# A change to a kernel

A Trainium2 kernel in raw Bass. Each change is traced through the code before it is run; then its result is given, and at the end why.

## The inputs

From the reference program:

~~~python
D_MODEL = 1024
BATCH = 1
SEQ = 256
DEPTH = 2
HEAD_DIM = 64
RWKV_DIM = 3 * D_MODEL // 8
CONV_DIM = D_MODEL // 4
ATTN_DIM = D_MODEL - RWKV_DIM - CONV_DIM
RWKV_HEADS = RWKV_DIM // HEAD_DIM
CONV_GROUPS = CONV_DIM // HEAD_DIM
ATTN_HEADS = ATTN_DIM // HEAD_DIM
DECAY_LORA = 32
ICLR_LORA = 32
VRES_LORA = 16
GATE_LORA = 64
RWKV_IN = 3 * RWKV_DIM + DECAY_LORA + ICLR_LORA + GATE_LORA
CONV_IN = 3 * CONV_DIM
ATTN_IN = 3 * ATTN_DIM
N_IN = RWKV_IN + CONV_IN + ATTN_IN
CONV_WIDTH = 3
DILATED_PATTERNS = ((128, 1), (512, 4), (2048, 16))
ATTN_BLOCK = 128
DIL_SPAN = ATTN_BLOCK * 16
ROPE_THETA = 10000.0
D_FF = 3584
N_EXPERTS = 8
TOP_K = 2
MOE_BLOCK = 128
N_DENSE = (DEPTH + 1) // 2
N_MOE = DEPTH // 2
NORM_EPS = 1e-6
GN_EPS = 64e-5
kernel_name = 'hybrid_rwkv7_shortconv_dilatedattn_moe'
~~~

The reference program's inputs, by name, type and shape:

~~~text
x: float32 [1, 256, 1024]
mix_norm: float32 [2, 1024]
w_in: float32 [2, 1024, 3200]
tshift_mu: float32 [2, 1280]
vres_w_in: float32 [1, 1024, 16]
vres_mu: float32 [1, 16]
vres_v0: float32 [1, 384]
vres_v2: float32 [1, 16, 384]
decay_w0: float32 [2, 384]
decay_w2: float32 [2, 32, 384]
iclr_a0: float32 [2, 384]
iclr_a2: float32 [2, 32, 384]
gate_g2: float32 [2, 64, 384]
k_k: float32 [2, 384]
k_a: float32 [2, 384]
r_k: float32 [2, 6, 64]
ln_x_w: float32 [2, 384]
ln_x_b: float32 [2, 384]
conv_w: float32 [2, 3, 256]
conv_out_norm: float32 [2, 4, 64]
q_norm: float32 [2, 64]
k_norm: float32 [2, 64]
attn_out_norm: float32 [2, 6, 64]
w_o: float32 [2, 1024, 1024]
ffn_norm: float32 [2, 1024]
dense_wg: float32 [1, 1024, 3584]
dense_wu: float32 [1, 1024, 3584]
dense_wd: float32 [1, 3584, 1024]
router: float32 [1, 1024, 8]
moe_wg: float32 [1, 8, 1024, 3584]
moe_wu: float32 [1, 8, 1024, 3584]
moe_wd: float32 [1, 8, 3584, 1024]
~~~

## The kernel

This version passes the check below. Parts that the changes do not touch are left out, as marked.

~~~python
from collections import namedtuple
from contextlib import ExitStack
import numpy as np
import concourse.bass as bass
from concourse import mybir
F32 = mybir.dt.float32
F32R = mybir.dt.float32r
I32 = mybir.dt.int32
U32 = mybir.dt.uint32
U8 = mybir.dt.uint8
ALU = mybir.AluOpType
ACT = mybir.ActivationFunctionType
AX = mybir.AxisListType
P = 128
D = 1024
T = 256
L = 2
# ... lines 18 to 25 left out
NE = 8
C = 64
NC = T // C
CW = 512
NJ = F // CW
HALF = KT * CW // 2
SLOTS = 6
DEEP = 12
FIRST_OVER = 4
# ... lines 35 to 41 left out
SEL_ROWS = 12
SEL_STEP = 32
SEL_GROUPS = (3, 2)
# ... lines 45 to 51 stand in the diff
PARAM_COLS = {}
_at = 0
for _name, _n in (("mix_norm", 8), ("mu", 10), ("w0", 3), ("a0", 3), ("k_k", 3), ("k_a", 3), ("r_k", 3), ("ln_w", 3),
                  ("ln_b", 3), ("conv_w", 6), ("conv_g", 2), ("q_g", 1), ("k_g", 1), ("out_g", 3), ("ffn_norm", 8),
                  ("vres_mu", 1), ("vres_v0", 3)):
# ... lines 57 to 63 stand in the diff
    def put(name, a):
        at, n = CONST_COLS[name]
        c[:a.shape[0], at:at + n] = a
# ... lines 67 to 79 left out
    seen = np.zeros((T, T))
    for window, dil in ((128, 1), (512, 4), (2048, 16)):
        seen += (q >= k) & (q - k <= window) & ((q - k) % dil == 0)
    bias = np.where(seen > 0, np.log(np.maximum(seen, 1)), -1e30)
# ... lines 84 to 89 stand in the diff
    for t in range(6):
# ... lines 91 to 103 left out
def decoder_trunk(nc, x, consts, masks, params, lora, vres_v2, w_in, w_tail, w_o, dense_wg, dense_wu, dense_wd,
                  router, gains, moe_wg, moe_wu, moe_wd, out):
    with ExitStack() as ctx:
        def sem(name):
            return ctx.enter_context(nc.semaphore(name))
        ring = ctx.enter_context(nc.sbuf_tensor("ring", [P, SLOTS, HALF], F32))
        ARENA = 26220
        arena = ctx.enter_context(nc.sbuf_tensor("arena", [P, ARENA], F32))
        mask8 = ctx.enter_context(nc.sbuf_tensor("mask8", [P, 12 * C], U8))
        EXTRA = 3072
# ... lines 114 to 121 stand in the diff
        acts_lo = ctx.enter_context(nc.sbuf_tensor("acts_lo", [P, KT * T], F32R))
        da_hi = ctx.enter_context(nc.sbuf_tensor("da_hi", [P, 4 * T], F32R))
        da_lo = ctx.enter_context(nc.sbuf_tensor("da_lo", [P, 4 * T], F32R))
        psum = ctx.enter_context(nc.psum_tensor("bank", [P, 8, 512], F32))
        bank = [psum[:, b, :] for b in range(8)]
# ... lines 127 to 132 left out
            def take(self, n):
                a = self.at
                self.at += n
                assert self.at <= self.size, (self.at, self.size)
                return self.ap[:, a:a + n]
# ... lines 138 to 146 left out
        rms, eps, gn_eps = small[:, 300:302], small[:, 302:303], small[:, 303:304]
        conv_rms = small[:, 304:312]
        x_sums, root_of = small[:, 312:314], small[:, 314:315]
# ... lines 150 to 193 left out
        moe = Region(arena[:, phase:ARENA], ARENA - phase)
# ... lines 195 to 202 left out
        yg = hT.rearrange("p k t -> p (k t)")[:, 0:D]
        token_gate = moe.take(4 * NE).rearrange("p (b e n) -> p b e n", b=2, e=NE)
        slot_gates = moe.take(2)
# ... lines 206 to 212 stand in the diff
        ahead_of = moe.take(NE * NE).rearrange("p (e f) -> p e f", e=NE)
        in_place = moe.take(NE * NE).rearrange("p (q e) -> p q e", q=NE)
# ... lines 215 to 228 left out
        def const(name, rows=P):
            at, n = CONST_COLS[name]
            return cst[0:rows, at:at + n]
# ... lines 232 to 234 left out
        def spread(ap, n):
            return ap.rearrange("p (a m) -> p a m", a=1).to_broadcast([ap.shape[0], n, ap.shape[1]])
        def stretch(ap, n):
            return ap.rearrange("p (m a) -> p m a", a=1).to_broadcast([ap.shape[0], ap.shape[1], n])
# ... lines 239 to 266 left out
        selin = const("selin").rearrange("p (t m) -> p t m", t=6)
        selout = const("selout", SEL_GROUPS[0] * SEL_STEP).rearrange("p (t m) -> p t m", t=6)
        lmask = mask8[:, :].rearrange("p (a l m) -> p a l m", a=2, l=6)
        eye = const("eye")
# ... lines 271 to 277 left out
        lo_ready = sem("lo_ready")
# ... lines 279 to 387 left out
        flag_ready = sem("flag_ready")
        rows_out = sem("rows_out")
        gain_in = sem("gain_in")
        router_set = sem("router_set")
        ht_ready = sem("ht_ready")
        hot_ready = sem("hot_ready")
        row_squared = sem("row_squared")
        pairs_done = sem("pairs_done")
        gate_ready = sem("gate_ready")
        out_set = sem("out_set")
        ga_done = sem("ga_done")
        ga_kept = sem("ga_kept")
        ga_low = sem("ga_low")
        raw_read = sem("raw_read")
        raw_kept = sem("raw_kept")
        sl_done = sem("sl_done")
        ac_ready = sem("ac_ready")
# ... lines 405 to 408 left out
        yg_kept = sem("yg_kept")
# ... lines 410 to 438 left out
        MOE0 = 2 * DENSE0 + 4 * 3 * NJ
# ... lines 440 to 453 left out
        ORDER = [("g", 0), ("u", 0)]
# ... lines 455 to 457 left out
        stream = []
# ... lines 459 to 472 left out
        slot_of, count_of, before = [], [], []
# ... lines 474 to 483 left out
        halves = {item[:4]: n for n, item in enumerate(stream)}
        EXPERT = [(kind, j, hf) for kind, j in ORDER for hf in range(2)]
        PER_E = len(EXPERT)
        FILLS = PER_E // SLOTS
        assert PER_E % SLOTS == 0
        e_slot = [(at_slot + i) % SLOTS for i in range(PER_E)]
# ... lines 490 to 500 stand in the diff
            EXPERT_B += [(kind, _j, hf) for hf in range(2) for kind in "gu"]
# ... lines 502 to 519 stand in the diff
            return slot_tile(slot).rearrange("p (k c) -> p k c", k=KT // 2)
# ... lines 521 to 531 left out
        def _(sp):
# ... lines 533 to 540 left out
            for n, (kind, l, j, hf, _) in enumerate(stream):
# ... lines 542 to 554 left out
                if n == 3:
                    sp.dma_start(mask_in, masks).then_inc(inputs_in, 16)
                    sp.dma_start(lora_w, lora.rearrange("l p n -> p l n")).then_inc(inputs_in, 16)
                    sp.dma_start(v2w[0:16, :], vres_v2).then_inc(inputs_in, 16)
                    sp.dma_start(router_w, router.rearrange("(k p) n -> p k n", p=P)).then_inc(inputs_in, 16)
            WEIGHTS = {"g": moe_wg, "u": moe_wu, "d": moe_wd}
# ... lines 561 to 596 stand in the diff
                    load_expert(0, EXPERT[i], e_slot[i])
                with sp.Fori(0, NE - 1) as e:
                    done = e * PIECES_E + 2 * base
                    for i in range(AHEAD, PER_E + AHEAD):
                        sp.wait_ge(lo_ready, done + 2 * (i - SLOTS + 1))
                        load_expert(e + i // PER_E, EXPERT[i % PER_E], e_slot[i % PER_E])
# ... lines 603 to 609 stand in the diff
        @block.gpsimd
        def _(pool):
            pool_steps = [0]
            def then(ins):
                pool_steps[0] += 1
                ins.then_inc(pool_step, 1)
                pool.wait_ge(pool_step, pool_steps[0])
# ... lines 617 to 639 left out
            for l in range(L):
# ... lines 641 to 645 left out
                pool.tensor_tensor(by_six(gram[2]), by_six(gram[2]), spread(const("incl"), 2 * HEADS),
                                   ALU.mult).then_inc(raw_masked, 1)
# ... lines 648 to 651 left out
# ... lines 652 to 679 stand in the diff
                return pe.matmul(out_, lhsT, rhs, start=start, stop=stop)
# ... lines 681 to 852 left out
                def place(b, h, c, q):
                    return bank[b + h % 2][q * C:(q + 1) * C, (c // 2 * NRT + h // 2) * C:(c // 2 * NRT + h // 2 + 1) * C]
# ... lines 855 to 1202 left out
                    def down(j, pieces=range(4)):
                        pe.wait_ge(da_low, j + 1)
                        for q in pieces:
                            pe.wait_ge(lo_ready, DENSE0 + 4 * place_of[("d", j)] + q + 1)
                            down_piece(j, q, range(KT)).then_inc(pc_free, 1)
# ... lines 1208 to 1237 left out
            mm(bank[6][:, 8:16], ones, sel[:, 0:8], False, True)
# ... lines 1239 to 1266 stand in the diff
                b = bank[(0 if kind == "g" else 2) + j % 2]
                for q in range(4):
                    pe.wait_ge(lo_ready, seen.pieces + (MOE0 + 4 * place_of[(kind, j)] + q + 1))
                    if kind == "g" and j == 0 and q % 2 == 0:
                        pe.wait_ge(ga_low, seen.low_x + (q // 2 + 1))
                    for i in range(2):
                        k = 2 * q + i
                        ks, cs = slice(k * P, (k + 1) * P), slice(i * CW, (i + 1) * CW)
                        last_ = three(b[:, :], xg_hi[:, ks], xg_lo[:, ks], w_hi[:, q, cs], w_lo[:, q, cs],
# ... lines 1276 to 1288 left out
            def down(j, seen):
                pe.wait_ge(at_low, seen.turned_kept + (j + 1))
                for q in range(4):
                    pe.wait_ge(lo_ready, seen.pieces + (MOE0 + 4 * place_of[("d", j)] + q + 1))
                    for hf in range(2):
                        last_ = down_half(j, q, hf)
                    last_.then_inc(pc_free, 1)
                    if j == NJ - 2 and q == 2:
                        turn(NJ - 1, seen)
            def full_chunks(seen):
                for j in range(1, NJ):
                    column_chunk("g", j, seen)
                    turn(j - 1, seen)
                    column_chunk("u", j, seen)
                    down(j - 1, seen)
# ... lines 1304 to 1329 left out
            def half_chunks(seen):
                for j in range(1, NJ):
# ... lines 1332 to 1334 left out
                    pe.wait_ge(ac_ready, seen.acts + j)
                    down_rows(j - 1, 0, seen)
# ... lines 1337 to 1379 stand in the diff
                with pe.Fori(0, NE - 1) as e:
# ... lines 1381 to 1384 left out
                    column_chunk("u", 0, over_seen(e + 1))
# ... lines 1386 to 1392 stand in the diff
                over_pass()
        @block.scalar
        def _(act):
            steps = [0]
            def then(ins):
                steps[0] += 1
                ins.then_inc(act_step, 1)
                act.wait_ge(act_step, steps[0])
# ... lines 1401 to 1597 left out
            def dense_split(kind, j, pieces=range(4)):
                for q in pieces:
                    n = halves[(kind, 0, j, q // 2)]
                    if q % 2 == 0:
                        act.wait_ge(ring_in[slot_of[n]], count_of[n])
                    act.wait_ge(pc_free, DENSE0 + 4 * place_of[(kind, j)] + q + 1)
                    copy(w_hi[:, q, :], ring[:, slot_of[n], q % 2 * PIECE:(q % 2 + 1) * PIECE]).then_inc(
                        hi_ready, 1)
            def split(kind, j, seen, pieces=range(4)):
                for q in pieces:
                    c = 4 * place_of[(kind, j)] + q
                    h = c // 2
                    if q % 2 == 0:
                        act.wait_ge(ring_in[seen.slots[h]], seen.fills + seen.counts[h])
                    act.wait_ge(pc_free, seen.pieces + (MOE0 + c + 1))
                    raw = slot_tile(seen.slots[h])[:, c % 2 * PIECE:(c % 2 + 1) * PIECE]
                    copy(w_hi[:, q, :], raw).then_inc(hi_ready, 1)
            for l in range(L):
# ... lines 1616 to 1656 left out
                for kind, n in [("cm", n) for n in (4, 5, 6, 7, 12, 13, 14, 15)]:
                    keep_unit(l, kind, n)
                    if (kind, n) == ("cm", 5):
# ... lines 1660 to 1662 left out
                        act.activation(w65, w65, ACT.Exp, scale=-DECAY).then_inc(w_ready, 1)
# ... lines 1664 to 1666 left out
                    if n in (7, 12, 13, 14):
                        split_out(l, (7, 12, 13, 14).index(n))
# ... lines 1669 to 1678 stand in the diff
                    norm(1, (wo_added, 0, 2), lambda pieces: dense_split("g", 0, pieces))
# ... lines 1680 to 1683 left out
                if l == 0:
# ... lines 1685 to 1706 left out
# ... lines 1707 to 1712 stand in the diff
            def gathered(seen):
                for f in range(2):
                    act.wait_ge(ga_done, seen.turned_x + (f + 1))
                    copy(xg_hi[:, f * CW:(f + 1) * CW], bank[1 + 2 * f][:, :]).then_inc(ga_kept, 1)
            def silu(j, seen):
                act.wait_ge(pc_free, seen.pieces + (MOE0 + 4 * (place_of[("g", j)] + 1) + PIECES))
                if j >= 2:
                    act.wait_ge(ac_ready, seen.acts + (j - 1))
                act.activation(sil_b[j % 2], bank[j % 2][:, :], ACT.Silu).then_inc(sl_done, 1)
# ... lines 1722 to 1724 left out
            def full_chunks(seen):
                for j in range(1, NJ):
# ... lines 1727 to 1730 left out
                    split("d", j - 1, seen)
# ... lines 1732 to 1743 stand in the diff
            def keep_raw(j, seen):
                act.wait_ge(raw_read, seen.halves + (place_b[("u", j, 1)] + 1))
                copy(raw_b[j % 2], bank[j % 2][:, :]).then_inc(raw_kept, 1)
            def half_silu(j, seen):
                act.wait_ge(at_done, seen.turned + (j + 1))
                if j >= 2:
# ... lines 1750 to 1783 stand in the diff
                split("u", 0, over_seen(0))
                silu(0, over_seen(0))
                with act.Fori(0, NE - 1) as e:
# ... lines 1787 to 1798 stand in the diff
                over_pass()
        @block.vector
        def _(dve):
            steps = [0]
            def then(ins):
                steps[0] += 1
                ins.then_inc(dve_step, 1)
                dve.wait_ge(dve_step, steps[0])
# ... lines 1807 to 2030 left out
            def dense_split(kind, j, pieces=range(4)):
                for q in pieces:
                    n = halves[(kind, 0, j, q // 2)]
                    dve.wait_ge(hi_ready, DENSE0 + 4 * place_of[(kind, j)] + q + 1)
                    TT(w_lo[:, q, :], ring[:, slot_of[n], q % 2 * PIECE:(q % 2 + 1) * PIECE],
                       w_hi[:, q, :].bitcast(F32), ALU.subtract).then_inc(lo_ready, 1)
            def split(kind, j, seen, pieces=range(4)):
                for q in pieces:
                    c = 4 * place_of[(kind, j)] + q
                    dve.wait_ge(hi_ready, seen.pieces + (MOE0 + c + 1))
                    raw = slot_tile(seen.slots[c // 2])[:, c % 2 * PIECE:(c % 2 + 1) * PIECE]
                    TT(w_lo[:, q, :], raw, w_hi[:, q, :].bitcast(F32), ALU.subtract).then_inc(lo_ready, 1)
# ... lines 2043 to 2046 left out
            for l in range(L):
# ... lines 2048 to 2135 left out
                for i in range(NRT):
                    STT(aT[:, i, :].rearrange("p (c t) -> p c t", c=NC),
                        kk[:, i, :].rearrange("p (c t) -> p c t", c=NC), -1.0, w65[:, i, :, 0:C],
# ... lines 2139 to 2146 stand in the diff
                    else:
                        dve.wait_ge(pc_free, PIECES + WO0[l] + KT)
# ... lines 2149 to 2156 stand in the diff
                    def dense_multiply(j):
# ... lines 2158 to 2214 left out
            def normal_rows(hf):
# ... lines 2216 to 2219 left out
                last.then_inc(ht_ready, 1)
            dve.wait_ge(gain_in, 16)
# ... lines 2222 to 2232 stand in the diff
                then(TT(per(others), counts, stretch(const("token"), NE), ALU.add))
# ... lines 2234 to 2237 left out
            def order_experts():
# ... lines 2239 to 2257 stand in the diff
                TS(flag[:, :], cmax, 0.0, None, ALU.is_gt).then_inc(flag_ready, 1)
                dve.wait_ge(flag_ready, 1)
# ... lines 2260 to 2264 left out
            def work_out_gates():
# ... lines 2266 to 2270 left out
                then(TT(per(cand), per(second), stretch(g2, NE), ALU.mult))
# ... lines 2272 to 2284 stand in the diff
                    fs = slice(f * CW, (f + 1) * CW)
                    TT(xg_lo[:, fs], bank[1 + 2 * f][:, :], xg_hi[:, fs].bitcast(F32), ALU.subtract).then_inc(ga_low, 1)
            def multiply(j, seen):
                dve.wait_ge(sl_done, seen.silus + (j + 1))
                dve.wait_ge(pc_free, seen.pieces + (MOE0 + 4 * (place_of[("u", j)] + 1) + PIECES))
# ... lines 2290 to 2312 left out
            def half_multiply(j, seen):
# ... lines 2314 to 2379 stand in the diff
# ... lines 2380 to 2387 left out
        return np.concatenate([v, v], axis=1).reshape(L, P, 1)
# ... lines 2389 to 2426 left out
~~~

## The check

Each version is built for the chip and then run in the instruction-level simulator with its race detector on. The run must end, and the outputs must be finite and agree with the reference within bounds. A version can fail by a data race, a semaphore race, a deadlock, NaN or inf, wrong values, a read of memory that it has not written, or a refusal by the build. The simulator fills memory that was never written with NaN and refuses most reads of bytes that still belong to an earlier tile.

## Change 1, to the kernel above

~~~diff
--- before.py
+++ after.py
@@ -45,7 +45,7 @@
 CONST_COLS = {}
 _at = 0
 for _name, _n in (("ident", P), ("ones", P), ("pair", P), ("cos", T), ("sin", T), ("strict", C),
-                  ("incl", C), ("eye", C), ("bias", 3 * P), ("iota", P), ("tri", P), ("token", 2), ("selin", 6 * SEL_STEP), ("selout", 6 * P)):
+                  ("incl", C), ("eye", C), ("bias", 3 * P), ("iota", P), ("tri", P), ("token", 2), ("place", NE), ("selin", 6 * SEL_STEP), ("selout", 6 * P)):
     CONST_COLS[_name] = (_at, _n)
     _at += _n
 N_CONST = _at
@@ -57,7 +57,9 @@
     PARAM_COLS[_name] = (_at, _n)
     _at += _n
 N_PARAM = _at
-PAIRS = NE // 2
+SEATS = tuple({"A": P, "B": C}[kind] for kind in "BABABAAB")
+FULL = SEATS.count(P)
+assert len(SEATS) == NE and SEATS[0] == C
 Seen = namedtuple("Seen", "pieces slots counts fills turned_x low_x acts turned turned_kept silus outs pairs halves raws")
 def constant_tables():
     c = np.zeros((P, N_CONST), np.float32)
@@ -84,6 +86,12 @@
     put("bias", np.concatenate([bias[:P, :P], bias[P:, :]], axis=1))
     put("iota", np.tile(i, (P, 1)))
     put("tri", i[:, None] < i[None, :])
+    place, at = np.zeros(NE), {P: 0, C: FULL}
+    for q in range(1, NE):
+        place[q] = at[SEATS[q]]
+        at[SEATS[q]] += 1
+    place[0] = NE - 1
+    put("place", np.tile(place, (P, 1)))
     put("token", np.stack([i, i + P], axis=1))
     selin = np.zeros((P, 6, SEL_STEP))
     selout = np.zeros((SEL_GROUPS[0] * SEL_STEP, 6, P))
@@ -114,8 +122,7 @@
         spare = ctx.enter_context(nc.sbuf_tensor("spare", [P, EXTRA], F32))
         flag = ctx.enter_context(nc.sbuf_tensor("flag", [P, 1], I32))
         order_id = ctx.enter_context(nc.sbuf_tensor("order_id", [P, NE], I32))
-        to_row = ctx.enter_context(nc.sbuf_tensor("to_row", [P, 1], U32))
-        to_half = ctx.enter_context(nc.sbuf_tensor("to_half", [P, 1], U32))
+        to_row = [ctx.enter_context(nc.sbuf_tensor(f"to_row{n}", [P, 1], U32)) for n in range(2)]
         w_hi = ctx.enter_context(nc.sbuf_tensor("w_hi", [P, PIECES, PIECE], F32R))
         w_lo = ctx.enter_context(nc.sbuf_tensor("w_lo", [P, PIECES, PIECE], F32R))
         acts_hi = ctx.enter_context(nc.sbuf_tensor("acts_hi", [P, KT * T], F32R))
@@ -206,7 +213,7 @@
         rank_sums = moe.take(3 * NE)
         act_b = [xT.rearrange("p k t -> p (k t)")[:, n * CW:(n + 1) * CW] for n in range(2)]
         sil_b = [xT.rearrange("p k t -> p (k t)")[:, n * CW:(n + 1) * CW] for n in range(2, 4)]
-        hot_full, hot_half = (moe.take(2 * P).rearrange("p (b s) -> p b s", b=2) for _ in range(2))
+        hot = [moe.take(2 * P).rearrange("p (b s) -> p b s", b=2) for _ in range(2)]
         raw_b = [spare[:, n * CW:(n + 1) * CW] for n in range(2)]
         yb = moe.take(CW)
         load_key, places, places_id, room, over_room = (moe.take(NE) for _ in range(5))
@@ -490,11 +497,9 @@
         PIECES_E = 2 * PER_E
         e_count = [16 * (filled[e_slot[i]] + i // SLOTS + 1) for i in range(PER_E)]
         e_before = [user[e_slot[i]] for i in range(SLOTS)]
-        DEEP_FILLS = 2 * PER_E // DEEP
-        assert 2 * PER_E % DEEP == 0
         deep_filled = filled + [0] * (DEEP - SLOTS - 3) + [1] * 3
-        p_slot = [(e_slot[:SLOTS] + list(range(SLOTS, DEEP)))[i % DEEP] for i in range(2 * PER_E)]
-        p_count = [16 * (deep_filled[p_slot[i]] + i // DEEP + 1) for i in range(2 * PER_E)]
+        p_slot = [(e_slot[:SLOTS] + list(range(SLOTS, DEEP)))[i % DEEP] for i in range(NE * PER_E)]
+        p_count = [16 * (deep_filled[p_slot[i]] + i // DEEP + 1) for i in range(NE * PER_E)]
         place_of = {key: i for i, key in enumerate(ORDER)}
         EXPERT_B = []
         for _j in range(NJ):
@@ -502,18 +507,17 @@
             EXPERT_B += [("d", _j - 1, hf) for hf in range(2) if _j]
         EXPERT_B += [("d", NJ - 1, hf) for hf in range(2)]
         place_b = {key: i for i, key in enumerate(EXPERT_B)}
-        def full_seen(r):
-            return Seen(r * PIECES_E, p_slot[:PER_E], p_count[:PER_E], r * (16 * DEEP_FILLS), r * 3, r * 2, r * (2 * NJ), r * (2 * NJ), r * NJ,
-                        r * (2 * NJ), r * 3, r, r * PER_E, r * NJ)
-        def half_seen(r):
-            return Seen(r * PIECES_E + PIECES_E, p_slot[PER_E:], p_count[PER_E:], r * (16 * DEEP_FILLS), r * 3 + 2, r * 2 + 2,
-                        r * (2 * NJ) + NJ, r * (2 * NJ) + NJ, r * NJ + NJ, r * (2 * NJ) + NJ, r * 3 + 2, r,
-                        r * PER_E, r * NJ)
+        def seen_before(q):
+            a, b = SEATS[:q].count(P), SEATS[:q].count(C)
+            at = slice(q * PER_E, (q + 1) * PER_E)
+            return Seen(a * PIECES_E, p_slot[at], p_count[at], 0, a * 2 + b, a * 2, q * NJ, q * NJ, a * NJ, q * NJ,
+                        a * 2 + b, q, b * PER_E, b * NJ)
         def over_seen(e):
-            a = full_seen(PAIRS)
-            return Seen(e * PIECES_E + a.pieces, e_slot, e_count, e * (16 * FILLS) + a.fills, e * 2 + a.turned_x, e * 2 + a.low_x,
-                        e * NJ + a.acts, e * NJ + a.turned, e * NJ + a.turned_kept, e * NJ + a.silus, e * 2 + a.outs,
-                        e + a.pairs, a.halves, a.raws)
+            a = seen_before(NE)
+            over_fills = 16 * (p_slot.count(e_slot[0]))
+            return Seen(e * PIECES_E + a.pieces, e_slot, e_count, e * (16 * FILLS) + over_fills, e * 2 + a.turned_x,
+                        e * 2 + a.low_x, e * NJ + a.acts, e * NJ + a.turned, e * NJ + a.turned_kept, e * NJ + a.silus,
+                        e * 2 + a.outs, e + a.pairs, a.halves, a.raws)
         def slot_tile(slot):
             return ring[:, slot, :] if slot < SLOTS else deep_slots[slot - SLOTS]
         def half_cols(slot):
@@ -561,36 +565,35 @@
             def load_expert(e, half, slot):
                 kind, j, hf = half
                 fetch(slot, WEIGHTS[kind][e][j, hf]).then_inc(ring_in[slot], 16)
-            def wait_read(r, i):
-                if i < PER_E:
-                    sp.wait_ge(lo_ready, MOE0 + r * PIECES_E + 2 * (i + 1))
+            def wait_read(n):
+                q, i = n // PER_E, n % PER_E
+                seen = seen_before(q)
+                if SEATS[q] == P:
+                    sp.wait_ge(lo_ready, MOE0 + seen.pieces + 2 * (i + 1))
                 else:
-                    sp.wait_ge(raw_read, r * PER_E + i - PER_E + 1)
-            def pair_pass():
-                for r in range(PAIRS):
-                    for i, half in enumerate(EXPERT + EXPERT_B):
-                        if r == 0 and i == PER_E:
-                            sp.wait_ge(flag_ready, 1)
-                        if i % PER_E == 0:
-                            q = 2 * r + i // PER_E
-                            e = sp.value_load(order_id[0:1, q:q + 1], min_val=0, max_val=NE - 1) if q else 0
-                        if i >= DEEP:
-                            wait_read(r, i - DEEP)
-                        elif r:
-                            wait_read(r - 1, i - DEEP + 2 * PER_E)
-                        elif i < SLOTS:
-                            sp.wait_ge(*stream[e_before[i]][4])
-                            if e_slot[i] >= FIRST_OVER:
+                    sp.wait_ge(raw_read, seen.halves + i + 1)
+            def first_pass():
+                for q in range(NE):
+                    if q == 1:
+                        sp.wait_ge(flag_ready, 1)
+                    e = sp.value_load(order_id[0:1, q:q + 1], min_val=0, max_val=NE - 1) if q else 0
+                    for i, half in enumerate(EXPERT if SEATS[q] == P else EXPERT_B):
+                        n = q * PER_E + i
+                        if n >= DEEP:
+                            wait_read(n - DEEP)
+                        elif n < SLOTS:
+                            sp.wait_ge(*stream[e_before[n]][4])
+                            if e_slot[n] >= FIRST_OVER:
                                 mixers_done(L - 1)
                         else:
                             mixers_done(L - 1)
                             sp.wait_ge(y_low, KT * L)
-                        load_expert(e, half, p_slot[i])
+                        load_expert(e, half, p_slot[n])
             AHEAD = EXPERT.index(("d", 0, 0)) + 1
             def over_pass():
-                base = MOE0 // 2 + PAIRS * PER_E
+                base = MOE0 // 2 + FULL * PER_E
                 for i in range(SLOTS):
-                    wait_read(PAIRS - 1, 2 * PER_E - 1)
+                    wait_read(NE * PER_E - 1)
                     load_expert(0, EXPERT[i], e_slot[i])
                 for i in range(SLOTS, AHEAD):
                     sp.wait_ge(lo_ready, 2 * (base + i - SLOTS + 1))
@@ -603,7 +606,7 @@
                 for i in range(AHEAD, PER_E):
                     sp.wait_ge(lo_ready, 2 * (base + (NE - 1) * PER_E + i - SLOTS + 1))
                     load_expert(NE - 1, EXPERT[i], e_slot[i])
-            pair_pass()
+            first_pass()
             over_full = sp.value_load(flag[0:1, 0:1])
             with sp.If(over_full > 0):
                 over_pass()
@@ -652,28 +655,27 @@
                 convolution(l)
                 pool.wait_ge(tt_done, 10 * l + 10)
                 pool.memset(y_cross[0:C, 0:RW], 0.0).then_inc(yc_zero, 1)
-            def add_rows(seen, done):
+            def add_rows(index, seen, done):
                 pool.wait_ge(gate_ready, seen.pairs + 1)
                 pool.wait_ge(yg_kept, seen.outs + 2)
-                pool.indirect_dma_start(out, bass.IndirectOffsetOnAxis(to_row[:, :], 0), yg, None,
+                pool.indirect_dma_start(out, bass.IndirectOffsetOnAxis(index[:, :], 0), yg, None,
                                         compute_op=ALU.add).then_inc(rows_out, 16)
                 pool.wait_ge(rows_out, 16 * (done + 1))
-            def add_halves(seen, done):
+            def add_halves(index, seen, done):
                 pool.wait_ge(gate_ready, seen.pairs + 1)
                 pool.wait_ge(yg_kept, seen.outs + 1)
                 pool.indirect_dma_start(out.rearrange("t (h d) -> (t h) d", h=2),
-                                        bass.IndirectOffsetOnAxis(to_half[:, :], 0), yb, None,
+                                        bass.IndirectOffsetOnAxis(index[:, :], 0), yb, None,
                                         compute_op=ALU.add).then_inc(rows_out, 16)
                 pool.wait_ge(rows_out, 16 * (done + 1))
             pool.wait_ge(out_set, 16)
-            for r in range(PAIRS):
-                add_rows(full_seen(r), 2 * r)
-                add_halves(half_seen(r), 2 * r + 1)
+            for q in range(NE):
+                (add_rows if SEATS[q] == P else add_halves)(to_row[q % 2], seen_before(q), q)
             pool.wait_ge(flag_ready, 1)
             over_full = pool.value_load(flag[0:1, 0:1])
             with pool.If(over_full > 0):
                 for e in range(NE):
-                    add_rows(over_seen(e), NE + e)
+                    add_rows(to_row[0], over_seen(e), NE + e)
         @block.tensor
         def _(pe):
             def mm(out_, lhsT, rhs, start=True, stop=True):
@@ -1239,28 +1241,28 @@
             mm(bank[6][:, 16:24], ones, sel[:, 0:8], True, False)
             mm(bank[6][:, 16:24], ones, sel[:, 8:16], False, True).then_inc(rank_done, 1)
             keep_awake(7, 1)
-            def gather(hots, tokens_ready=False):
+            def gather(hots, rows):
                 pe.wait_ge(hot_ready, hots)
                 for f in range(2):
-                    if tokens_ready:
-                        pe.wait_ge(ht_ready, f + 1)
                     for i in range(4):
                         k = 4 * f + i
                         for b in range(2):
                             last_ = mm(bank[1 + 2 * f][:, i * P:(i + 1) * P], h_tok[:, b, k * P:(k + 1) * P],
-                                       hot_full[:, b, :], b == 0, b == 1)
+                                       rows[:, b, :], b == 0, b == 1)
                     last_.then_inc(ga_done, 1)
-            def gather_half(hots):
+            def gather_half(hots, rows, tokens_ready=False):
                 pe.wait_ge(hot_ready, hots)
                 for k in range(KT):
+                    if tokens_ready and k % 4 == 0:
+                        pe.wait_ge(ht_ready, k // 4 + 1)
                     for b in range(2):
                         last_ = mm(bank[1][:, k * C:(k + 1) * C], h_tok[:, b, k * P:(k + 1) * P],
-                                   hot_half[:, b, 0:C], b == 0, b == 1)
+                                   rows[:, b, 0:C], b == 0, b == 1)
                 last_.then_inc(ga_done, 1)
-            def slot_pairs(e, hot, at):
+            def slot_pairs(e, rows, at):
                 for b in range(2):
-                    last_ = mm(bank[7][:, at:at + 2], hot[:, b, :], token_gate[:, b, e, :], b == 0, b == 1)
-                return last_
+                    last_ = mm(bank[7][:, at:at + 2], rows[:, b, :], token_gate[:, b, e, :], b == 0, b == 1)
+                last_.then_inc(pairs_done, 1)
             def column_chunk(kind, j, seen):
                 if j >= 2:
                     pe.wait_ge(ac_ready, seen.acts + (j - 1))
@@ -1337,43 +1339,38 @@
                     if j == NJ - 1:
                         turn_half(j, seen)
                     down_rows(j - 1, 1, seen)
-            def pair(r, first_one=False, last_one=False):
-                full, half_ = full_seen(r), half_seen(r)
-                full_chunks(full)
-                gather_half(r * 2 + 3)
-                if not first_one:
-                    pe.wait_ge(gate_ready, full.pairs)
-                slot_pairs(r * 2, hot_full, 0)
-                slot_pairs(r * 2 + 1, hot_half, 2).then_inc(pairs_done, 1)
-                down(NJ - 1, full)
-                pe.wait_ge(ga_kept, half_.turned_x + 1)
-                for hf in range(2):
-                    half_columns(0, hf, half_)
-                pe.wait_ge(yg_kept, full.outs + 2)
-                half_chunks(half_)
-                if not last_one:
-                    gather(r * 2 + 4)
-                pe.wait_ge(ac_ready, half_.acts + NJ)
-                for hf in range(2):
-                    down_rows(NJ - 1, hf, half_)
-                if not last_one:
-                    column_chunk("g", 0, full_seen(r + 1))
-                    column_chunk("u", 0, full_seen(r + 1))
-                    pe.wait_ge(yg_kept, half_.outs + 1)
-            def pair_pass():
-                gather(1, True)
-                column_chunk("g", 0, full_seen(0))
-                column_chunk("u", 0, full_seen(0))
-                pair(0, first_one=True)
-                with pe.Fori(1, PAIRS - 1) as r:
-                    pair(r)
-                pair(PAIRS - 1, last_one=True)
+            def expert(q):
+                seen, after = seen_before(q), seen_before(q + 1)
+                (full_chunks if SEATS[q] == P else half_chunks)(seen)
+                if q + 1 < NE:
+                    (gather if SEATS[q + 1] == P else gather_half)(q + 3, hot[(q + 1) % 2])
+                if q >= 2:
+                    pe.wait_ge(gate_ready, q - 1)
+                slot_pairs(q, hot[q % 2], q % 2 * 2)
+                if SEATS[q] == P:
+                    down(NJ - 1, seen)
+                else:
+                    pe.wait_ge(ac_ready, seen.acts + NJ)
+                    for hf in range(2):
+                        down_rows(NJ - 1, hf, seen)
+                if q + 1 < NE:
+                    begin(q + 1)
+                    pe.wait_ge(yg_kept, after.outs)
+            def begin(q):
+                seen = seen_before(q)
+                if SEATS[q] == P:
+                    column_chunk("g", 0, seen)
+                    column_chunk("u", 0, seen)
+                else:
+                    pe.wait_ge(ga_kept, seen.turned_x + 1)
+                    for hf in range(2):
+                        half_columns(0, hf, seen)
             def over_start(e, hots):
-                gather(hots)
+                gather(hots, hot[0])
                 pe.wait_ge(gate_ready, over_seen(e).pairs)
-                slot_pairs(e, hot_full, 0).then_inc(pairs_done, 1)
+                slot_pairs(e, hot[0], 0)
             def over_pass():
-                hots = 2 * PAIRS + 2
+                hots = NE + 2
                 over_start(0, hots)
                 column_chunk("g", 0, over_seen(0))
                 column_chunk("u", 0, over_seen(0))
@@ -1386,7 +1383,10 @@
                     pe.wait_ge(yg_kept, over_seen(e).outs + 2)
                 full_chunks(over_seen(NE - 1))
                 down(NJ - 1, over_seen(NE - 1))
-            pair_pass()
+            gather_half(1, hot[0], True)
+            begin(0)
+            for q in range(NE):
+                expert(q)
             pe.wait_ge(flag_ready, 1)
             over_full = pe.value_load(flag[0:1, 0:1])
             with pe.If(over_full > 0):
@@ -1669,10 +1669,8 @@
                 recurrence(l)
                 if l:
                     act.dma_start(gain_rows, gains).then_inc(gain_in, 16)
-                    split("g", 0, full_seen(0), range(0, 2))
                     for hf in range(2):
                         keep_rows(hf)
-                    split("g", 0, full_seen(0), range(2, 4))
                     act.wait_ge(ss_ready, 4)
                     act.activation(rms, rms, ACT.Sqrt, bias=eps, scale=1.0 / D).then_inc(rt_ready, 1)
                 else:
@@ -1707,6 +1705,7 @@
                     dense_split("d", NJ - 1)
             act.wait_ge(route_act, 1)
             act.activation(top_gap, top_gap, ACT.Exp).then_inc(route_exp, 1)
+            act.activation(root_of, eps, ACT.Silu)
             def write_rows():
                 act.wait_ge(act_turned, 4)
                 act.dma_start(out.rearrange("(b p) d -> p b d", p=P), x_tok).then_inc(out_set, 16)
@@ -1732,12 +1731,12 @@
                 split("d", NJ - 1, seen, range(0, TURN_AT))
                 turned(NJ - 1, seen)
                 split("d", NJ - 1, seen, range(TURN_AT, 4))
-            def keep_out(seen):
+            def keep_out(q, seen):
                 act.wait_ge(pc_free, seen.pieces + (MOE0 + PIECES_E + PIECES))
                 act.wait_ge(gate_ready, seen.pairs + 1)
                 for hf in range(2):
                     act.activation(yg[:, hf * 512:(hf + 1) * 512], bank[4 + hf][:, :], ACT.Identity,
-                                   scale=slot_gates[:, 0:1]).then_inc(yg_kept, 1)
+                                   scale=slot_gates[:, q:q + 1]).then_inc(yg_kept, 1)
             def half_x(seen):
                 act.wait_ge(ga_done, seen.turned_x + 1)
                 copy(xb.rearrange("p k t -> p (k t)"), bank[1][:, :]).then_inc(ga_kept, 1)
@@ -1750,34 +1749,39 @@
                     act.wait_ge(ac_ready, seen.acts + (j - 1))
                 act.activation(sil_t[j % 2], bank[6][:, :].rearrange("p (q g t) -> p q g t", q=4, g=2)[:, :, 0, :],
                                ACT.Silu).then_inc(sl_done, 1)
-            def keep_half_out(seen):
+            def keep_half_out(q, seen):
                 act.wait_ge(raw_read, seen.halves + PER_E)
-                act.activation(yb, bank[4][:, :], ACT.Identity, scale=slot_gates[:, 1:2]).then_inc(yg_kept, 1)
-            def pair(r, last_one):
-                full, half_ = full_seen(r), half_seen(r)
-                full_chunks(full)
-                half_x(half_)
-                keep_out(full)
-                keep_raw(0, half_)
-                for j in range(1, NJ):
-                    half_silu(j - 1, half_)
-                    keep_raw(j, half_)
-                half_silu(NJ - 1, half_)
-                if not last_one:
-                    gathered(full_seen(r + 1))
-                    split("g", 0, full_seen(r + 1))
-                keep_half_out(half_)
-                if not last_one:
-                    split("u", 0, full_seen(r + 1))
-                    silu(0, full_seen(r + 1))
-            def pair_pass():
-                gathered(full_seen(0))
-                write_rows()
-                split("u", 0, full_seen(0))
-                silu(0, full_seen(0))
-                with act.Fori(0, PAIRS - 1) as r:
-                    pair(r, False)
-                pair(PAIRS - 1, True)
+                act.wait_ge(gate_ready, seen.pairs + 1)
+                act.activation(yb, bank[4][:, :], ACT.Identity, scale=slot_gates[:, q:q + 1]).then_inc(yg_kept, 1)
+            def expert(q):
+                seen = seen_before(q)
+                if SEATS[q] == P:
+                    full_chunks(seen)
+                else:
+                    for j in range(1, NJ):
+                        half_silu(j - 1, seen)
+                        keep_raw(j, seen)
+                    half_silu(NJ - 1, seen)
+                if q + 1 < NE:
+                    begin(q + 1)
+                last = [n for n in range(q) if SEATS[n] == SEATS[q]][-1:]
+                if last:
+                    act.wait_ge(rows_out, 16 * (last[0] + 1))
+                (keep_out if SEATS[q] == P else keep_half_out)(q % 2, seen)
+                if q + 1 < NE:
+                    go_on(q + 1)
+            def begin(q):
+                if SEATS[q] == P:
+                    gathered(seen_before(q))
+                    split("g", 0, seen_before(q))
+                else:
+                    half_x(seen_before(q))
+            def go_on(q):
+                if SEATS[q] == P:
+                    split("u", 0, seen_before(q))
+                    silu(0, seen_before(q))
+                else:
+                    keep_raw(0, seen_before(q))
             def over_pass():
                 gathered(over_seen(0))
                 split("g", 0, over_seen(0))
@@ -1787,12 +1791,16 @@
                     full_chunks(over_seen(e))
                     gathered(over_seen(e + 1))
                     split("g", 0, over_seen(e + 1))
-                    keep_out(over_seen(e))
+                    keep_out(0, over_seen(e))
                     split("u", 0, over_seen(e + 1))
                     silu(0, over_seen(e + 1))
                 full_chunks(over_seen(NE - 1))
-                keep_out(over_seen(NE - 1))
-            pair_pass()
+                keep_out(0, over_seen(NE - 1))
+            begin(0)
+            write_rows()
+            go_on(0)
+            for q in range(NE):
+                expert(q)
             act.wait_ge(flag_ready, 1)
             over_full = act.value_load(flag[0:1, 0:1])
             with act.If(over_full > 0):
@@ -2139,8 +2147,6 @@
                         ALU.mult, ALU.mult)
                 TT(bT, a_gate, inv_w, ALU.mult).then_inc(rw_ready, 1)
                 recurrence(l)
-                first_pieces = (lambda pieces: split("g", 0, full_seen(0), pieces)) if l else (
-                    lambda pieces: dense_split("g", 0, pieces))
                 for j in range(4):
                     if j < 3:
                         dve.wait_ge(wo_done, 3 * l + j + 1)
@@ -2149,8 +2155,8 @@
                     two = xT[:, 2 * j:2 * j + 2, :]
                     TT(two, two, bank[WO_BANKS[j]][:, :].rearrange("p (k t) -> p k t", k=2), ALU.add).then_inc(
                         wo_added, 1)
-                    if j in (0, 2):
-                        first_pieces(range(j // 2, j // 2 + 1))
+                    if l == 0 and j in (0, 2):
+                        dense_split("g", 0, range(j // 2, j // 2 + 1))
                 dve.wait_ge(wo_added, 4 * l + 4)
                 if l == 0:
                     norm(1, 0, "ffn_norm", lambda pieces: dense_split("g", 0, pieces))
@@ -2222,11 +2228,10 @@
             normal_rows(0)
             dve.wait_ge(rank_done, 1)
             then(STT(rank_first, per(bank[6][:, 0:16])[:, :, 0], 1.0, per(sel)[:, :, 0], ALU.add, ALU.mult))
-            STT(hot_full, spread(const("iota"), 2), 1.0, stretch(rank_first, P), ALU.add,
+            STT(hot[0][:, :, 0:C], spread(const("iota")[:, 0:C], 2), 1.0, stretch(rank_first, C), ALU.add,
                 ALU.is_equal).then_inc(hot_ready, 1)
+            TS(rank_sums, bank[6][:, 0:3 * NE], 1.0, None, ALU.mult)
             normal_rows(1)
-            TS(rank_sums, bank[6][:, 0:3 * NE], 1.0, None, ALU.mult)
-            split("g", 0, full_seen(0), range(2, 3))
             def finish_ranks():
                 others = cand
                 counts = rank_sums[:, 16:24].rearrange("p (b e) -> p b e", b=1).to_broadcast([P, 2, NE])
@@ -2239,19 +2244,16 @@
                 row = const("iota")[:, 0:NE]
                 counts = rank_sums[:, 16:24]
                 then(STT(load_key, counts, float(NE), row, ALU.mult, ALU.subtract))
-                then(TS(load_key[:, 0:1], load_key[:, 0:1], float(4 * T * NE), None, ALU.add))
+                then(TS(load_key[:, 0:1], load_key[:, 0:1], -float(4 * T * NE), None, ALU.add))
                 then(TT(ahead_of, spread(load_key, NE), stretch(load_key, NE), ALU.is_gt))
                 then(dve.tensor_reduce(places, ahead_of, AX.X, ALU.add))
-                place_row = row.rearrange("p (a r u) -> p r a u", a=2, u=1).to_broadcast([P, PAIRS, 2, NE])
-                then(TT(in_place.rearrange("p (r a) e -> p r a e", a=2),
-                        places.rearrange("p (a b e) -> p a b e", a=1, b=1).to_broadcast([P, PAIRS, 2, NE]), place_row,
-                        ALU.is_equal))
+                then(TT(in_place, spread(places, NE), stretch(const("place"), NE), ALU.is_equal))
             def name_experts():
                 row = const("iota")[:, 0:NE]
                 then(TT(ahead_of, in_place, spread(row, NE), ALU.mult))
                 then(dve.tensor_reduce(places_id, ahead_of, AX.X, ALU.add))
                 then(dve.tensor_copy(order_id[:, :], places_id))
-                then(TS(room, places, PAIRS - 0.5, float(P - C), ALU.is_lt, ALU.mult))
+                then(TS(room, places, FULL - 0.5, float(P - C), ALU.is_lt, ALU.mult))
                 then(TS(room, room, float(C), None, ALU.add))
                 then(TT(over_room, rank_sums[:, 16:24], room, ALU.subtract))
                 then(dve.tensor_reduce(cmax, over_room, AX.X, ALU.max))
@@ -2272,13 +2274,17 @@
                 then(TT(gates, gates, cand, ALU.add))
             def by_expert(e):
                 return per(rank_of)[:, :, e]
-            def place_full(e):
-                TT(hot_full, spread(const("iota"), 2), stretch(by_expert(e), P), ALU.is_equal).then_inc(hot_ready, 1)
-            def place_half(e):
-                TT(hot_half.rearrange("p b (h s) -> p b h s", h=2),
+            def place(q, ready=0):
+                if ready:
+                    dve.wait_ge(pairs_done, ready)
+                if SEATS[q] == P:
+                    return place_full(q, q % 2)
+                TT(hot[q % 2].rearrange("p b (h s) -> p b h s", h=2),
                    const("iota")[:, 0:C].rearrange("p (a b s) -> p a b s", a=1, b=1).to_broadcast([P, 2, 2, C]),
-                   by_expert(e).rearrange("p (b h s) -> p b h s", h=1, s=1).to_broadcast([P, 2, 2, C]),
+                   by_expert(q).rearrange("p (b h s) -> p b h s", h=1, s=1).to_broadcast([P, 2, 2, C]),
                    ALU.is_equal).then_inc(hot_ready, 1)
+            def place_full(e, n):
+                TT(hot[n], spread(const("iota"), 2), stretch(by_expert(e), P), ALU.is_equal).then_inc(hot_ready, 1)
             def gathered(seen, halves_=range(2)):
                 for f in halves_:
                     dve.wait_ge(ga_kept, seen.turned_x + (f + 1))
@@ -2314,66 +2320,62 @@
                 dve.wait_ge(sl_done, seen.silus + (j + 1))
                 TT(act_t[j % 2], sil_t[j % 2], bank[6][:, :].rearrange("p (q g t) -> p q g t", q=4, g=2)[:, :, 1, :],
                    ALU.mult).then_inc(ac_ready, 1)
-            def read_pairs(seen, written):
+            def read_pairs(n, seats, seen, written):
                 dve.wait_ge(pairs_done, seen.pairs + 1)
                 if written is not None:
                     dve.wait_ge(rows_out, written)
-                dve.tensor_copy(to_row[:, :], bank[7][:, 0:1])
-                TS(to_half[:, :], bank[7][:, 2:3], 2.0, const("pair")[:, C:C + 1], ALU.mult, ALU.add)
-                dve.tensor_copy(slot_gates, bank[7][:, 0:4].rearrange("p (a n) -> p a n", a=2)[:, :, 1]).then_inc(
-                    gate_ready, 1)
-            def pair(r, hooks, written, last_one=False):
-                full, half_ = full_seen(r), half_seen(r)
-                full_chunks(full, hooks)
-                read_pairs(full, written)
-                for j in range(NJ):
-                    half_multiply(j, half_)
-                    if j == 2 and not last_one:
-                        place_full(r * 2 + 2)
-                if not last_one:
-                    gathered(full_seen(r + 1))
-                    split("g", 0, full_seen(r + 1))
-                    split("u", 0, full_seen(r + 1))
-                    split("g", 1, full_seen(r + 1))
+                if seats == P:
+                    dve.tensor_copy(to_row[n][:, :], bank[7][:, 2 * n:2 * n + 1])
+                else:
+                    TS(to_row[n][:, :], bank[7][:, 2 * n:2 * n + 1], 2.0, const("pair")[:, C:C + 1], ALU.mult, ALU.add)
+                dve.tensor_copy(slot_gates[:, n:n + 1], bank[7][:, 2 * n + 1:2 * n + 2]).then_inc(gate_ready, 1)
+            def expert(q, hooks):
+                seen = seen_before(q)
+                if SEATS[q] == P:
+                    full_chunks(seen, hooks)
+                    read_pairs(q % 2, SEATS[q], seen, 16 * (q - 1) if q >= 2 else None)
+                else:
+                    for j in range(NJ):
+                        half_multiply(j, seen)
+                        if j in hooks:
+                            hooks[j]()
+                    read_pairs(q % 2, SEATS[q], seen, 16 * (q - 1) if q >= 2 else None)
+                if q + 1 < NE and SEATS[q + 1] == P:
+                    begin(seen_before(q + 1))
+            def begin(seen):
+                gathered(seen)
+                split("g", 0, seen)
+                split("u", 0, seen)
+                split("g", 1, seen)
             def set_orders():
                 in_order(per(rank_of), rank)
                 in_order(token_gate[:, :, :, 1], gates)
             def place_first():
                 TS(token_gate[:, :, :, 0], stretch(const("token"), NE), 1.0, None, ALU.mult)
-                place_full(0)
-                place_half(1)
-            def pair_pass():
-                gathered(full_seen(0))
-                split("g", 0, full_seen(0), range(3, 4))
-                split("u", 0, full_seen(0))
-                split("g", 1, full_seen(0))
-                dve.wait_ge(ga_done, 2)
-                pair(0, {2: finish_ranks, 3: order_experts, 4: name_experts, 5: work_out_gates,
-                         6: lambda: (set_orders(), place_first())}, None)
-                with dve.Fori(1, PAIRS - 1) as r:
-                    pair(r, {6: lambda: place_half(r * 2 + 1)}, r * 32)
-                pair(PAIRS - 1, {6: lambda: place_half(2 * PAIRS - 1)}, (PAIRS - 1) * 32, True)
+                dve.wait_ge(ga_done, 1)
+                place(0)
+                place(1)
+            def first_pass():
+                expert(0, {0: finish_ranks, 1: order_experts, 2: name_experts, 3: work_out_gates,
+                           4: lambda: (set_orders(), place_first())})
+                for q in range(1, NE):
+                    at = 6 if SEATS[q] == P else 2
+                    expert(q, {at: lambda: place(q + 1, q)} if q + 1 < NE else {})
             def over_pass():
-                dve.wait_ge(pairs_done, PAIRS)
+                dve.wait_ge(pairs_done, NE)
                 then(TT(per(rank_of), per(rank), spread(room, 2), ALU.subtract))
                 TS(token_gate[:, :, :, 1], per(gates), 1.0, None, ALU.mult)
-                place_full(0)
-                gathered(over_seen(0))
-                split("g", 0, over_seen(0))
-                split("u", 0, over_seen(0))
-                split("g", 1, over_seen(0))
-                read_pairs(over_seen(0), 16 * NE)
+                place_full(0, 0)
+                begin(over_seen(0))
+                read_pairs(0, P, over_seen(0), 16 * NE)
                 with dve.Fori(0, NE - 1) as e:
                     dve.wait_ge(pairs_done, over_seen(e).pairs + 1)
-                    place_full(e + 1)
+                    place_full(e + 1, 0)
                     full_chunks(over_seen(e))
-                    gathered(over_seen(e + 1))
-                    split("g", 0, over_seen(e + 1))
-                    split("u", 0, over_seen(e + 1))
-                    split("g", 1, over_seen(e + 1))
-                    read_pairs(over_seen(e + 1), e * 16 + 16 * (NE + 1))
+                    begin(over_seen(e + 1))
+                    read_pairs(0, P, over_seen(e + 1), e * 16 + 16 * (NE + 1))
                 full_chunks(over_seen(NE - 1))
-            pair_pass()
+            first_pass()
             over_full = dve.value_load(flag[0:1, 0:1])
             with dve.If(over_full > 0):
                 over_pass()
~~~

### Trace

1. The diff, in order.
- Constants: a "place" table of NE columns, so N_CONST grows by 8. `SEATS` is B A B A B A A B (64 or 128 rows), `FULL` is 4.
- SBUF: `to_row` becomes two tensors and `to_half` goes. `hot` is two buffers of the old size.
- Counting: `seen_before(q)`, `over_seen`, `p_slot`, `p_count`.
- SP: `first_pass`, `wait_read`, `over_pass` base.
- Pool: `add_rows`/`add_halves` take an index and run in seat order.
- PE: gather variants, `slot_pairs` at bank 7 columns 0 or 2, `expert`, `begin`.
- ACT: early splits removed, a Silu into `root_of`, `expert`/`begin`/`go_on`, a `rows_out` wait.
- DVE: early split removed, `rank_sums` moved up, sort key and `in_place`, `place`, `read_pairs`, `expert`.

2. Space. The tensor list is unchanged in total: `to_half` is replaced by the second `to_row`. Visible tensors: ring 49152, arena 104880, mask8 768, spare 12288, w_hi and w_lo 32768, acts 16384, da 8192, small ones 44, about 224476 bytes before and after. `cst` has no tensor in the printed list, so it probably lies in the arena, where 8 more columns are needed. The takes that would show the slack are left out. This stays open as a small risk.

3. Permutation. `load_key[:, 0:1]` now drops by 8192, so expert 0 has place 7. The table gives place[0]=7, q1=0, q2=4, q3=1, q4=5, q5=2, q6=3, q7=6: a permutation. `room` gives 128 to places 0..3, exactly the A seats. Expert 0 gets 64, and the first gather uses `hot[0][:, :, 0:C]`, ranks below 64. Consistent.

4. Hot counts. Increments: the first STT 1, place(0) 2, place(1) 3, place(q+1) q+3. PE waits 1, then `q + 3`. The last is 9, and over adds 10 = `NE + 2`. Are live buffers overwritten? place(0) rewrites hot[0] after `dve.wait_ge(ga_done, 1)`, which the single increment of `gather_half` meets. place(q+1) waits `pairs_done` >= q, so slot_pairs(q-1), the last reader of that buffer, is finished. Closed.

5. Bank 7. `slot_pairs(q)` waits only `gate_ready, q - 1`, so could DVE still read bank 7 for q-1? Different columns of one bank still collide by the Trainium skill's PSUM page. For q=1, PE first passes hot_ready 4; place(2) sits in DVE's expert(1), behind read_pairs(0). For q=7 there is no gather, but half_chunks waited on `ac_ready, seen.acts + j`, and those increments come from DVE after read_pairs(6). DVE is strict FIFO and increments on completion, so the read is over.

6. `to_row` and `slot_gates`. read_pairs(q) waits rows_out 16(q-1), meaning adds 0..q-2 landed; the pair index was last used by q-2. ACT's read of that gate precedes `yg_kept`, which precedes that DMA. Pool waits each add fully before the next, so no two share the count. `yg` and `yb` are guarded by `rows_out, 16 * (last[0] + 1)`; for q=6 last is 5, value 96. Can that wait lock? Add 5 needs gate_ready 6 and expert 5's keep_out, both earlier in their streams. No cycle.

7. Seen values. q=0: all zero. q=1: a=0, b=1: turned_x 1, outs 1, halves 42, acts 7. q=5: a=2, b=3: pieces 2*84, turned_x 7, turned_kept 14. q=6: a=3, b=3: turned_x 9. End: a=4, b=4: turned_x 12, outs 12, pairs 8. Each gather gives 2 or 1 `ga_done`, each keep 2 or 1 `yg_kept`. They agree.

8. SP. 336 halves over 12 slots are 28 fills per slot; `p_count` is absolute and fills is 0. `wait_read(n - DEEP)` at n=42 is half 30 of expert 0: raw_read 31. At n=84 it is half 30 of expert 1: lo_ready MOE0+62. Slot reuse is ordered. Expert 0 does not need `order_id`; the flag wait at q=1 is met by the hook at DVE j=2, for which expert 0's early halves suffice. over_fills is 16*28 = 448, the old value.

9. First expert as B. `gather_half(1, hot[0], True)` waits ht_ready 1 at k=0 and 2 at k=4. Bank 6 is soon rewritten by turn_half(0): `TS(rank_sums, bank[6]...)` now stands before `normal_rows(1)`, whose ht_ready increment PE needs at k=4. Bank 4: down_rows(0) waits ac_ready 1, behind ACT's half_silu, which follows `act.wait_ge(act_turned, 4)`. Bank 0: half_columns(0) follows `ga_kept`. Whether `xb`, `sil_t` or `raw_b` share bytes with `x_tok`, still being read by the out DMA, is in lines left out.

10. Transitions. B to A: gather writes banks 1 and 3 once raw 5 is kept; chunk g 0 writes bank 0 after `ac_ready` acts+7. A to B: slot_pairs aside, the PE order is the old pair's order, and half_columns waits ga_kept. A to A (5 to 6): after full_chunks(5) the j=5 readers of banks 1 and 3 are behind turn(5), and down(6) waits `at_low` for turned 7 before bank 0 is rewritten. `pe.wait_ge(yg_kept, after.outs)` protects banks 4 and 5: after q=5 it is 9, which keep_out(5) reaches.

11. Lock across ACT, DVE and PE at A to A. DVE: full_chunks(5), read_pairs(5), begin(6). ACT: full_chunks(5), gathered(6), split g 0, keep_out(5), go_on. keep_out needs gate_ready 6 (DVE before begin) and PE's down(6), before PE's begin(6). DVE's `split("g", 1)` waits on ACT later, which waits on nothing DVE has yet to do beyond that point. It advances. Removed early splits: `begin` on both engines covers all four g 0 pieces at q=1, once each, so hi_ready and lo_ready stay matched.

12. `act.activation(root_of, eps, ACT.Silu)` writes one column and carries no increment of its own. The other uses of `root_of` are not printed. The name and an eps input fit a table warm-up, but that is not shown.

13. Over pass: place_full(0, 0) after pairs_done 8; `keep_out(0, ...)` uses gate column 0, read_pairs writes column 0. Sums `e * 16 + 16 * (NE + 1)` still match eight earlier adds plus over adds.

14. Weighing. No printed line leads to a failure. What remains is possible only in unseen lines: arena slack for 8 columns, aliases of the half buffers now used first, and `root_of`. The riskiest new access is slot_pairs(q) beside DVE's bank 7 read of q-1, closed by the `ac_ready` waits inside the chunks. The forecast is a pass.

Verdict before the run: it passes the check (chance of passing: 77 in 100).

### Result

The version passed the check. It also gave the right result on a Trainium2 chip.

## Why change 1 passed

A near version failed with a data race:

~~~text
PsumBankConflict: PSUM bank conflict (core 0): PE WRITE(bank) and the earlier DVE READ(bank) both use PSUM bank 6, partitions 0-31, and nothing orders them: the earlier instruction is DVE instruction #616 and engine PE is only synchronized with DVE instructions through #615.
Prior Instruction I-16821 : DVE TensorScalarPtr out=[dt.float32@arena_set+24364:[[26220, 128], [1, 24]]] in=[dt.float32@bank_set+3072:[[4096, 128], [1, 24]], 1] op0=AluOpType.mult reverse0=False op1=AluOpType.bypass reverse1=False apply_transpose=False is_tensor_scalar_addr=False is_scalar_tensor_tensor=False is_tensor_tensor_scan=False negate_second_output=False 
[cut]
~~~

From that version to this one:

~~~diff
--- before.py
+++ after.py
@@ -2231,6 +2231,6 @@
             STT(hot[0][:, :, 0:C], spread(const("iota")[:, 0:C], 2), 1.0, stretch(rank_first, C), ALU.add,
                 ALU.is_equal).then_inc(hot_ready, 1)
+            TS(rank_sums, bank[6][:, 0:3 * NE], 1.0, None, ALU.mult)
             normal_rows(1)
-            TS(rank_sums, bank[6][:, 0:3 * NE], 1.0, None, ALU.mult)
             def finish_ranks():
                 others = cand
~~~

The closest risk is PSUM bank 6 at the start of the pass. The first expert is now a 64-row one, and its transposes use bank 6: `half_silu` reads `bank[6]` after `at_done`. DVE also copies the routing sums out of it with `TS(rank_sums, bank[6][:, 0:3 * NE], ...)`.

In the passing version that copy stands before `normal_rows(1)`, whose last instruction increments `ht_ready`. `gather_half(1, hot[0], True)` waits for `ht_ready` 2 at k = 4. DVE runs in FIFO order, so PE knows the copy is done before it goes on to bank 6.

In the near version the copy came after `normal_rows(1)`. The message gives DVE #616 reading 24 columns at `bank_set+3072`, which is 6 * 512 and 3 * NE, while PE is synchronized only through #615. That is likely the `ht_ready` increment. The PE write is likely in `turn_half(0)`; the message is cut before it. DVE's next increment that PE waits on, `ac_ready`, comes after that write.

The old kernel had the late copy too, but `split("g", 0, full_seen(0), range(2, 3))` followed it, and PE waited on its `lo_ready`.

The deciding order comes from the code and the message. The PSUM page of the Trainium skill adds that two engines on one bank and quadrant collide even in different columns. The near version on a chip: not run.

The trace in hindsight. Step 9 decided it: it named bank 6, `turn_half(0)` and the copy placed before the `ht_ready` increment, though it did not say that nothing else would order the two. Step 14 ranked another access as riskiest, bank 7 in `slot_pairs`, which did hold.

Open doubts the passed check settles for this version: the arena holds the 8 added columns if `cst` lies there, a place that step 2 guessed (the build); no race on `root_of` (step 12) and none through `xb`, `sil_t` or `raw_b` (step 9) in the simulator run. Steps 9, 10 and 12 rested partly on left-out lines. The chip run shows only that its result was right.

To carry over. When a change moves a new kind of work to the front of a pass, take each PSUM bank it writes and find the last read by another engine. Then check that this read carries, or precedes on its own queue, a compute instruction's or an explicit drain's increment for which the writer waits, directly or through another engine.
